# A change to a kernel

A Trainium2 kernel in Tile. Each change is traced through the code before it is run; then its result is given, and at the end why.

## The inputs

From the reference program:

~~~python
D_MODEL = 1024
BATCH = 1
SEQ = 1024
DEPTH = 2
EPS = 1e-6
ROPE_THETA = 10000.0
MASK_VALUE = -1e30
DN_HEADS = 4
DN_DK = 128
DN_DV = 128
DN_CONV = 4
DN_CHUNK = 64
SC_CHANNELS = 512
SC_CONV = 3
HG_HEADS = 4
HG_DK = 128
HG_DV = 128
HG_CHUNK = 64
SWA_PATTERNS = ((128, 1), (512, 4), (2048, 16))
SWA_HEADS = 4
SWA_DH = 128
FFN_HIDDEN = -(-8 * D_MODEL // (3 * 256)) * 256
DN_W = DN_HEADS * DN_DK
DN_VW = DN_HEADS * DN_DV
AB_SPLITS = (2 * DN_W + DN_VW, DN_VW, DN_HEADS, DN_HEADS, SC_CHANNELS, SC_CHANNELS, SC_CHANNELS)
AB_IN = sum(AB_SPLITS)
AB_OUT = DN_VW + SC_CHANNELS
HG_W = HG_HEADS * HG_DK
HG_VW = HG_HEADS * HG_DV
SWA_W = len(SWA_PATTERNS) * SWA_HEADS * SWA_DH
CD_SPLITS = (HG_W, HG_W, HG_VW, HG_VW, SWA_W, SWA_W, SWA_W)
CD_IN = sum(CD_SPLITS)
CD_OUT = HG_VW + SWA_HEADS * SWA_DH
N_EVEN = (DEPTH + 1) // 2
N_ODD = DEPTH // 2
kernel_name = 'hybrid_deltanet_shortconv_hgrn2_dilated_swa'
_drawn_inputs = setup_inputs
def setup_inputs(seed: int = 0) -> dict:
    key = jax.random.key(seed)
    keys = iter(jax.random.split(key, 24))
    f32 = jnp.float32
    def dense(shape, fan_in):
        return jax.random.normal(next(keys), shape, f32) * (fan_in ** -0.5)
    def gain(shape):
        return 1.0 + 0.02 * jax.random.normal(next(keys), shape, f32)
    x = jax.random.normal(next(keys), (BATCH, SEQ, D_MODEL), f32)
    norm_mix_g = gain((DEPTH, D_MODEL))
    norm_ffn_g = gain((DEPTH, D_MODEL))
    norm_final_g = gain((D_MODEL,))
    ab_w_in = dense((N_EVEN, D_MODEL, AB_IN), D_MODEL)
    dn_conv_w = dense((N_EVEN, DN_CONV, 2 * DN_W + DN_VW), DN_CONV)
    dn_a_log = jnp.log(jax.random.uniform(next(keys), (N_EVEN, DN_HEADS), f32, 1.0, 16.0))
    dt = jnp.exp(jax.random.uniform(next(keys), (N_EVEN, DN_HEADS), f32, math.log(1e-3), math.log(1e-1)))
    dn_dt_bias = dt + jnp.log(-jnp.expm1(-dt))
    dn_norm_g = gain((N_EVEN, DN_DV))
    sc_conv_w = dense((N_EVEN, SC_CONV, SC_CHANNELS), SC_CONV)
    ab_w_out = dense((N_EVEN, AB_OUT, D_MODEL), AB_OUT)
    cd_w_in = dense((N_ODD, D_MODEL, CD_IN), D_MODEL)
    hg_lower_bounds = 0.1 * jax.random.normal(next(keys), (N_ODD, HG_W), f32)
    hg_norm_g = gain((N_ODD, HG_DV))
    cd_w_out = dense((N_ODD, CD_OUT, D_MODEL), CD_OUT)
    ffn_w_gate = dense((DEPTH, D_MODEL, FFN_HIDDEN), D_MODEL)
    ffn_w_up = dense((DEPTH, D_MODEL, FFN_HIDDEN), D_MODEL)
    ffn_w_down = dense((DEPTH, FFN_HIDDEN, D_MODEL), FFN_HIDDEN)
    return {'x': x, 'norm_mix_g': norm_mix_g, 'norm_ffn_g': norm_ffn_g, 'norm_final_g': norm_final_g,
            'ab_w_in': ab_w_in, 'dn_conv_w': dn_conv_w, 'dn_a_log': dn_a_log, 'dn_dt_bias': dn_dt_bias,
            'dn_norm_g': dn_norm_g, 'sc_conv_w': sc_conv_w, 'ab_w_out': ab_w_out,
            'cd_w_in': cd_w_in, 'hg_lower_bounds': hg_lower_bounds, 'hg_norm_g': hg_norm_g,
            'cd_w_out': cd_w_out, 'ffn_w_gate': ffn_w_gate, 'ffn_w_up': ffn_w_up, 'ffn_w_down': ffn_w_down}
def setup_inputs(seed=0):
    import zlib
    import numpy as np
    out = dict(_drawn_inputs(seed))
    spreads = {}
    factors = {'norm_ffn_g': 3.262, 'norm_final_g': 2.998, 'dn_norm_g': 7.178, 'hg_norm_g': 8.0}
    for name, (base, spread) in spreads.items():
        noise = np.random.default_rng([zlib.crc32(name.encode()), seed]).standard_normal(out[name].shape)
        drawn = base * np.exp(spread * noise) if base else spread * noise
        out[name] = jnp.asarray(drawn.astype(out[name].dtype))
    for name, factor in factors.items():
        out[name] = (out[name] * factor).astype(out[name].dtype)
    return out
~~~

## The kernel

This version passes the check below. Parts that the changes do not touch are left out, as marked.

~~~python
from contextlib import ExitStack
import numpy as np
import concourse.bass as bass
import concourse.tile as tile
from concourse import mybir
from concourse._compat import with_exitstack
F32 = mybir.dt.float32
F32R = mybir.dt.float32r
I32 = mybir.dt.int32
AF = mybir.ActivationFunctionType
ALU = mybir.AluOpType
PSUM = bass.MemoryType.PSUM
DRAM = bass.MemoryType.DRAM
MULT, ADD, SUB, MAX, MIN = ALU.mult, ALU.add, ALU.subtract, ALU.max, ALU.min
P = 128
T_LEN = 1024
DM = 1024
KT = DM // P
NH = 2
HT = 512
ALL = slice(0, HT)
EPS = 1e-6
NEG = -1e30
NF = 22
# ... lines 25 to 31 stand in the diff
CX = 3 * P + P + 96
def weight_chunks():
    n = [("ab", j) for j in range(16)] + [("abg", j) for j in range(12)] + [("abo", j) for j in range(8)]
    n += [("cd", j) for j in range(52)] + [("cdo", j) for j in range(8)]
    for layer in range(2):
        n += [("g", layer, f) for f in range(NF)] + [("u", layer, f) for f in range(NF)]
    return {k: i for i, k in enumerate(n)}
W_AT = weight_chunks()
@with_exitstack
def hybrid_trunk_kernel(ctx: ExitStack, tc: tile.TileContext, x_t, w_all, w_down, w_ba, vecs, c_f, c_i, c_rope, out):
    nc = tc.nc
    V, S, G, T = nc.vector, nc.scalar, nc.gpsimd, nc.tensor
    dma = nc.sync.dma_start
# ... lines 45 to 55 left out
    dr = ctx.enter_context(pool("dr", space=DRAM))
# ... lines 57 to 69 left out
    def psg():
        return ps.tile([P, HT], F32, tag="g", name="psg", bufs=2)
    def psu():
        return ps.tile([P, HT], F32, tag="u", name="psu", bufs=3)
    def psm():
        return ps.tile([P, HT], F32, tag="m", name="psm", bufs=3)
    def split(hi, lo, src, eng=V):
        S.copy(hi, src)
# ... lines 78 to 80 left out
    def wload(*names):
        us = []
        for n in names:
            us.append(unit())
            raw = ring.tile([P, DM], F32, tag="raw", name="raw", bufs=2)
            dma(raw, w_all[W_AT[n]])
            split(us[-1][:, 0, :], us[-1][:, 1, :], raw)
        return us
    def wk(w, i):
        return tuple(w[i][:, z, :].rearrange("p (k c) -> p k c", k=KT) for z in range(2))
    def mm3(o, terms, first=True, last=True, **kw):
        n = len(terms)
        for i, (lh, ll, rh, rl) in enumerate(terms):
            T.matmul(o, lh, rh, start=first and i == 0, stop=False, **kw)
            T.matmul(o, lh, rl, start=False, stop=False, **kw)
            T.matmul(o, ll, rh, start=False, stop=last and i == n - 1, **kw)
    def hk(hn, z, k):
        return hn[k // KH][z][:, k % KH, :]
    def proj(w, hn, order=range(KT), o=None, first=True, last=True):
        o = psu() if o is None else o
        mm3(o, [(w[0][:, k, :], w[1][:, k, :], hk(hn, 0, k), hk(hn, 1, k)) for k in order], first, last)
        return o
    def quarter(pool_=None, name="hn"):
        p, n = (hnp, 8) if pool_ is None else (pool_, 6)
        return tuple(p.tile([P, KH, HT], F32R, tag="hn", name=name + "hl"[z], bufs=n) for z in range(2))
    hd = [[dr.tile([P, KT, HT], F32, name=f"hd{j}{i}") for i in range(NH)] for j in range(3)]
    cat = [[dr.tile([KT, P, HT], F32, name=f"cat{i}{j}") for j in range(NH)] for i in range(2)]
    class Trunk:
# ... lines 109 to 116 left out
        def begin(self, half, src, ds=range(KT)):
            self.h[half] = [self.hp.tile([P, KH, HT], F32, tag=f"h{half}{i}", name=f"h{half}{i}", bufs=1)
# ... lines 119 to 123 left out
        def at(self, half, d):
            return self.h[half][d // KH][:, d % KH, :]
        def piece(self, half, d, eng=None, cols=ALL, n=None, alone=True):
# ... lines 127 to 136 left out
            if n == KT - 1 and alone:
# ... lines 138 to 140 left out
        def rms(self, half, cols=ALL, between=lambda: None):
# ... lines 142 to 147 left out
            for i, x in enumerate(parts):
                for j in range(n):
                    T.matmul(st[:, j:j + 1], x[:, j * P:(j + 1) * P], onesn, start=i + j == 0,
# ... lines 151 to 157 left out
        def spread(self, r):
            n = r.shape[1]
            pb = psm()[:, 0:n * P]
            for j in range(n):
                T.transpose(pb[:, j * P:(j + 1) * P], r[:, j:j + 1].to_broadcast([P, P]), ident)
            return pb
        def save(self, half, d, dst):
            dma(dst[:, d, :], self.at(half, d))
        def scale(self, half, row, pb, ks=range(KT)):
# ... lines 167 to 169 left out
        def norm(self, half, row, dg=None):
            pb = self.spread(self.rms(half) if dg is None else dg)
            hn = [quarter(), quarter()]
            for k in range(KT):
                self.scale(half, row, pb, (k,))
                split(hk(hn, 0, k), hk(hn, 1, k), self.at(half, k))
            return hn
# ... lines 177 to 179 left out
    def norm_first(tr, row, dg):
        pb = tr.spread(dg)
        b11, b21 = quarter(), quarter()
        for i, q in enumerate((b11, b21)):
            for k in (0, 2):
                tr.scale(0, row, pb, range(i * KH + k, i * KH + k + 2))
                splits(q, tr.h[0][i], ((k, k + 2),))
        return b11, b21
    class Up:
        def __init__(self, layer, left):
            self.layer, self.left, self.n = layer, left, 0
            self.hid = dr.tile([NH, NF, P, HT], F32, name=f"hid{layer}")
            self.ts = dr.tile([4, NF // 2, P, HT], F32, name=f"ts{layer}")
            self.sums_d = dr.tile([4, P, ND], F32, name=f"sd{layer}")
            self.tiles, self.mid, self.blocks, self.block = {}, {}, 0, None
# ... lines 195 to 203 left out
        def take(self):
            self.n += 1
            i = self.n - 9
            return self.right.tile([P, 2, DM], F32R, tag=f"w{i % 6}", name="w", bufs=1) if i >= 0 and i % 6 < 2 else unit()
        def part(self, f, src, left, right, later=None, u=None):
            u = u or self.take()
            c = slice(0 if left else HT, DM)
            if later:
                S.copy(u[:, 0, c], src[:, c])
# ... lines 213 to 216 left out
        def named(self, f, u, left, right):
            v = u.rearrange("p z (k c) -> p z k c", k=KT)
            for i, n in enumerate((left, right)):
                if n:
                    self.units[f][n] = tuple(v[:, z, i * KH:(i + 1) * KH] for z in range(2))
# ... lines 222 to 237 left out
        def prod(self, o, f, name, b, first=True, last=True):
            w = self.units[f][name]
            mm3(o, [(w[0][:, k, :], w[1][:, k, :], b[0][:, k, :], b[1][:, k, :]) for k in range(KH)], first, last,
                skip_group_check=True)
        def p1(self, f, b):
            self.x[f] = psu()
# ... lines 244 to 247 left out
        def snap(self, f):
            g = self.g1[f] = self.gate()
            S.copy(g, self.x[f])
# ... lines 251 to 266 left out
        def p6(self, f, t2):
            self.prod(self.x[f], f, "s2", t2, first=False)
            s = self.u2[f] = self.kept(f < 3, "u2")
            S.copy(s, self.x[f])
        def p7(self, f, t3):
            self.prod(self.x[f], f, "s3", t3, first=False)
        def add22(self, f):
            c = self.c22[f] = self.kept(f >= 3, "c22")
            S.copy(c, self.x[f])
# ... lines 276 to 305 left out
        def combine(self, f):
# ... lines 307 to 316 left out
            for i, x in enumerate((t2, t3, h0)):
                dma(self.ts[i + 1, g], x)
        def block_load(self):
            if self.blocks < ND // SB:
                c = slice(self.blocks * SB, (self.blocks + 1) * SB)
# ... lines 322 to 324 left out
                self.blocks += 1
# ... lines 326 to 338 left out
        def run(self, tr, row, b11, b21, hx, close, left, right):
# ... lines 340 to 343 left out
            with tc.manual_schedule(engines={E.PE, E.DVE, E.Activation, E.Pool, E.SP}):
                self.p7(2, t3)
                for f in range(3, NF - 1):
                    self.pair(f, b11, b21, b22, t1, t2, t3, t4)
                self.last_pair(b11, b21, b22, t1, t2, t3, t4, hx)
            self.combine(NF - 1)
        def pair(self, f, b11, b21, b22, t1, t2, t3, t4):
# ... lines 351 to 389 left out
            self.p5(f, t1, psg())
# ... lines 391 to 394 left out
        def last_pair(self, b11, b21, b22, t1, t2, t3, t4, hx):
            f = NF - 1
            raws = []
# ... lines 398 to 403 left out
            def ask(i, raw):
                n = min(2, NF // 2 - 2 * i)
                raws.append((raw.rearrange("p (f t) -> p f t", f=2)[:, 0:n], n))
                dma(raws[-1][0], self.hid[0, 2 * i:2 * i + n].rearrange("f p t -> p f t"))
            def operand(p=None):
                raw, n = raws.pop(0)
                q = (p or hnp).tile([P, KH, HT], F32R, tag="hn", name="hidq", bufs=6 if p else 8)
# ... lines 411 to 448 left out
            self.p5(f, t1, psg())
# ... lines 450 to 457 left out
            x = self.bank = psu()
            for k in range(NF // 2):
                w, b = self.lead_w[k // 8], self.lead[k // 2]
                c = slice(k % 8 * P, k % 8 * P + P)
                mm3(x, [(w[:, 0, c], w[:, 1, c], b[:, k % 2, :], b[:, 2 + k % 2, :])], k == 0, k == NF // 2 - 1,
                    skip_group_check=True)
            self.end(f, t4, b22)
        def turn(self, tr, row, b11, b21, hx, close, left, right):
            def sub(eng, dst, x, y):
                eng.tensor_tensor(dst, x, y, op=SUB)
            xa = hx.tile([P, 2, DM], F32, tag="hn", name="xa", bufs=6)
            xu = hx.tile([P, 2, DM], F32R, tag="hn", name="xu", bufs=6)
            for i, kind in enumerate("gu"):
# ... lines 471 to 489 left out
            self.p2(0, b21, psg())
            pb = tr.spread(dg)
            self.p1(1, b11)
            self.p2(1, b21, psg())
# ... lines 494 to 498 left out
            lo, hi = slice(0, 2), slice(2, 4)
# ... lines 500 to 502 left out
            def comb(t, dst, x, y, between=lambda: None):
                for c in (lo, hi):
                    sub(V, dst[:, c, :], x[:, c, :], y[:, c, :])
# ... lines 506 to 595 left out
            q = p.tile([P, KH, HT], F32R, tag="hn", name="hidq", bufs=b)
# ... lines 597 to 600 left out
        def add(half, d, o, cols=ALL, done=True):
# ... lines 602 to 684 left out
    def mixer_ab(hn, rb, hp, tr, first, second, close, wba):
# ... lines 686 to 700 left out
        def lead(o, half, carry=None):
# ... lines 702 to 720 left out
        def ba_rows(half, bat):
            for tt in range(4):
                c = half * 32 + tt * 8
                T.matmul(sums[:, c:c + 8], bat[:, tt * P:(tt + 1) * P], sel, start=True, stop=True)
        early = {}
        os3 = [proj(wk(wqk, 0), hn[0]), proj(wk(wqk, 1), hn[0])]
        ob = ba_sum(0)
        r = tr.rms(0)
        os3.append(proj(wk(wvz, 0), hn[0], range(KH), last=False))
        pb = tr.spread(r)
        proj(wk(wvz, 0), hn[0], range(KH, KT), os3[2], first=False)
        second(0)
        S.copy(rb[0], pb)
        for which, o in enumerate(os3):
            early[0, which] = lead(o, 0)
        bat = ba_take(0, ob)
        early[0, 3] = proj(wk(wvz, 1), hn[0])
        ba_rows(0, bat)
        second(1)
        early[1, 0] = proj(wk(wqk, 0), hn[1])
        ob = ba_sum(1)
        second(2)
        early[1, 1] = proj(wk(wqk, 1), hn[1])
# ... lines 744 to 746 left out
        with ExitStack() as es:
# ... lines 748 to 755 left out
            def scalars():
                with ExitStack() as e2:
# ... lines 758 to 781 left out
                    yield
                    o = psm()
                    g2 = sca["g"].rearrange("p c h -> p (c h)")
                    T.matmul(o[:, 0:32], tri, g2, start=True, stop=True)
                    T.matmul(o[:, 32:64], ones, g2, start=True, stop=True)
# ... lines 787 to 789 left out
                    yield
                    o = psm()
                    T.transpose(o[:32, 0:P], sca["gc"].rearrange("p c h -> p (c h)"), ident)
# ... lines 793 to 802 left out
            def z_gate(h, half, w, o=None):
                o = o or proj(w, hn[half])
# ... lines 805 to 811 left out
            def short_conv(tick):
                def ticked(w, half):
                    o = psu()
                    for k in range(KT):
                        proj(w, hn[half], (k,), o, first=k == 0, last=k == KT - 1)
                        if k < KT - 1:
                            tick()
                    return o
                for hh in range(2):
                    wb = wload(("abg", 2 * hh), ("abg", 2 * hh + 1))
                    for i in range(2):
                        h = 2 * hh + i
                        w = wload(("abg", 4 + h), ("abg", 8 + h))
                        cs = fil.tile([P, 2 + T_LEN], F32, tag="cs", name="cs", bufs=1)
                        G.memset(cs[:, 0:2], 0.0)
                        for half in range(NH):
# ... lines 828 to 831 left out
                            tick()
# ... lines 833 to 842 left out
                            tick()
# ... lines 844 to 848 left out
                            tick()
            ea = es.enter_context(ExitStack())
            if True:
# ... lines 852 to 854 left out
                def conv_silu(h, which, w, half, carry, d):
                    xp = early.pop((h * 2 + half, which), None) or proj(w, hn[half])
# ... lines 857 to 872 left out
                def chunk_mats(h, half, kk, v):
# ... lines 874 to 878 left out
                    for i, (src, at0) in enumerate(((kk[:, 0, :], 0), (v, P), (kk[:, 1, :], None))):
                        o = psm()
                        for c in range(4):
                            T.transpose(o[:, c * P:(c + 1) * P], src[:, c * P:(c + 1) * P], ident)
                        if at0 is not None:
                            S.copy(cx[:, :, at0:at0 + P], o.rearrange("p (c d) -> p c d", c=4))
# ... lines 885 to 908 left out
                    for c2 in range(2):
                        o = psg()
                        for i in range(2):
                            c = c2 * 2 + i
                            T.matmul(o[:, i * 256:(i + 1) * 256].rearrange("p (a t) -> p a t", a=2),
# ... lines 914 to 922 left out
                    yield
                    o = psm()
                    for c in range(4):
                        T.transpose(o[:, c * P:(c + 1) * P], nn[:, c, :], ident)
# ... lines 927 to 941 left out
                for u in range(8):
                    h, half = divmod(u, 2)
                    if half == 0:
                        wqk, wvz = first if h == 0 else (wload(("ab", h), ("ab", 4 + h)),
                                                         wload(("ab", 8 + h), ("ab", 12 + h)))
# ... lines 947 to 958 left out
            def inverses():
# ... lines 960 to 974 left out
                with ExitStack() as e2:
# ... lines 976 to 982 left out
                    T.transpose(o[:32, 0:P], sca["bk"].rearrange("p c h -> p (c h)"), ident)
# ... lines 984 to 1013 left out
            def delta(yd, xd, load_al, load_cx):
# ... lines 1015 to 1028 left out
                def level1(c, lv):
                    yt, x64, e0 = yts[c % 2], x64s[c % 2], c * 4
                    for h in range(4):
                        for r in (0, 64):
                            T.matmul(lv[r:r + 32, h * 32:(h + 1) * 32], als[c][r + 32:r + 64, h, r:r + 32],
                                     yd[r + 32:r + 64, e0 + h, :], start=True, stop=True)
                    yield
# ... lines 1036 to 1044 left out
                def level2(c, lv):
                    yt, x64, z1 = yts[c % 2], x64s[c % 2], z1s.pop(c)
                    for h in range(4):
                        for r in (0, 64):
                            T.matmul(lv[r:r + 32, 256 + h * 32:256 + (h + 1) * 32], xd[r:r + 32, c * 4 + h, :],
                                     z1[r:r + 32, h, :], start=True, stop=True)
                    yield
# ... lines 1052 to 1057 left out
                def level3(c, lv):
                    al, yt = als.pop(c), yts[c % 2]
                    for h in range(4):
                        T.matmul(lv[0:64, 256 + h * 64:256 + (h + 1) * 64], al[64:128, h, 0:64],
                                 yt[64:128, h, 64:128], start=True, stop=True)
                    yield
                    z2 = z2s[c] = bp.tile([64, 4, 64], F32, tag="z2", name="z2", bufs=1)
                    S.copy(z2, lv[0:64, 256:512].rearrange("p (h t) -> p h t", h=4))
                    load_al(c + 3)
                def level4(c, lv):
                    yt, x64, z2 = yts[c % 2], x64s[c % 2], z2s.pop(c)
                    for h in range(4):
                        T.matmul(lv[0:64, h * 64:(h + 1) * 64], x64[:, h, :], z2[:, h, :], start=True, stop=True)
                    yield
# ... lines 1072 to 1075 left out
                def given(c):
                    kc, sp_ = kcs.pop(c), sts[c]
                    pk = psm()
                    for h in range(4):
                        T.matmul(pk[:, h * P:(h + 1) * P], kc[:, h, :], sp_[:, h, :], start=True, stop=True)
# ... lines 1081 to 1085 left out
                def values(c):
                    r = rhs.pop(c) if c else cxs[c][:, :, P:2 * P]
                    pu = psm()
                    for h in range(4):
                        T.matmul(pu[:, h * P:(h + 1) * P], ys[c][:, h, :], r[:, h, :], start=True, stop=True)
# ... lines 1091 to 1095 left out
                    S.copy(u, v4(pu))
                    uu[c] = u, u2
                def state(c):
                    cx, sp_, u2 = cxs[c], sts[c], uu[c][1]
                    p2 = psm()
                    for h in range(4):
                        T.matmul(p2[:, h * P:(h + 1) * P], cx[:, h, 0:P], u2[:, h, :], start=True, stop=True)
# ... lines 1103 to 1109 left out
                def outputs(c):
                    cx, sp_, u = cxs[c], sts[c], uu.pop(c)[0]
                    po = psm()
                    for h in range(4):
                        if c:
                            T.matmul(po[:, h * P:(h + 1) * P], cx[:, h, 3 * P:4 * P], sp_[:, h, :],
                                     start=True, stop=False)
                        T.matmul(po[:, h * P:(h + 1) * P], cx[:, h, 2 * P:3 * P], u[:, h, :], start=c == 0, stop=True)
                    load_cx(c + 3)
                    os_ = os_all[c] = bt("os")
                    V.tensor_copy(os_, v4(po))
                    oq = bt("oq", bufs=1)
                    S.activation(oq, v4(po), AF.Square)
                    ss = us[c] = bt("ss", [4])
                    V.tensor_reduce(ss, oq, axis=mybir.AxisListType.X, op=ADD)
                def gated(c):
                    half, cc = divmod(c, 4)
# ... lines 1127 to 1137 left out
                    for h in range(4):
                        T.transpose(o[:, h * P:(h + 1) * P], on[:, h, :], ident)
# ... lines 1140 to 1144 left out
                def levels(*fs):
                    fs = [(f, c) for f, c in fs if 0 <= c < 8]
                    if fs:
                        o = psg()
# ... lines 1149 to 1152 left out
                for c in range(-3, 8):
                    if c >= 1:
# ... lines 1155 to 1157 left out
                        yield 3
                    if c > -3:
# ... lines 1160 to 1162 left out
                        yield 3
# ... lines 1164 to 1168 left out
                    yield 3
                gated(6)
                yield 3
                yield 4
                gated(7)
            def small():
                yield 4
                step(8, 0)
                yield 12
                parts = inverses()
                yield 84
                yield from delta(*parts)
            work, left = small(), [0]
            def tick():
                left[0] -= 1
                if left[0] < 1:
                    left[0] = next(work, 1000)
            with tc.manual_schedule(engines={mybir.EngineType.PE}):
                left[0] = next(work)
                short_conv(tick)
                for _ in work:
# ... lines 1190 to 1196 stand in the diff
        with ExitStack() as es:
            def tl(tag, shape=(HT,), bufs=1):
                return wp.tile([P] + list(shape), F32, tag=tag, name=tag, bufs=bufs)
            def hl(tag, shape=(HT,), bufs=1):
# ... lines 1201 to 1216 stand in the diff
            raw = vec[:, R_LB:R_LB + 4]
            V.tensor_tensor(e, raw, raw, op=SUB)
            S.activation(e, e, AF.Exp)
            V.reciprocal(s2, e)
            V.tensor_tensor(e, e, s2, op=MULT)
            V.tensor_tensor(lb, e, e, op=SUB)
            V.tensor_scalar(omlb, lb, -1.0, 1.0, op0=MULT, op1=ADD)
            rmask = hl("rmask")
            dma(rmask, c_f[:, C_RM:C_END])
# ... lines 1226 to 1246 stand in the diff
                    tick(1)
                    o = proj(wk(w, 1), hn[half])
# ... lines 1249 to 1254 stand in the diff
                kk = hl("kk", bufs=2)
                t = hl("t", bufs=1)
                S.activation(t, b, AF.Exp, scale=-1.0)
                V.tensor_scalar(b, t, 1.0, None, op0=ADD)
                V.reciprocal(b, b)
                V.scalar_tensor_tensor(kk, t, omlb[:, h:h + 1], b, op0=MULT, op1=MULT)
                S.activation(t, b, AF.Ln, scale=omlb[:, h:h + 1], bias=lb[:, h:h + 1])
                V.tensor_tensor_scan(b, rmask, t, 0.0, op0=MULT, op1=ADD)
                def decayed(bs):
                    n = HT // (2 * bs)
# ... lines 1265 to 1271 stand in the diff
                    if bs > 1:
                        V.tensor_tensor(mb[:, :, 0, :], ref, bb[:, :, 0, :], op=SUB)
                        S.activation(m, m, AF.Exp)
                        V.tensor_tensor(mb[:, :, 0, :], mb[:, :, 0, :], kb[:, :, 0, :], op=MULT)
                    else:
                        S.activation(mb[:, :, 1, :], mb[:, :, 1, :], AF.Exp)
                        G.tensor_copy(mb[:, :, 0, :], kb[:, :, 0, :])
                    V.tensor_tensor(mb[:, :, 1, :], mb[:, :, 1, :], qb[:, :, 1, :], op=MULT)
                    return m
                def blocks(od, a, x):
                    for c in range(4):
                        for r in range(4):
                            z = slice(c * P + r * 32, c * P + (r + 1) * 32)
                            T.matmul(od[r * 32:(r + 1) * 32, c * 32:(c + 1) * 32], a[:, z], x[:, z],
# ... lines 1286 to 1325 stand in the diff
                V.tensor_tensor(q, q, t, op=MULT)
                ebl = hl("ebl", (4,), 2)
                V.tensor_copy(ebl, c4(t)[:, :, P - 1])
# ... lines 1329 to 1354 stand in the diff
                    if c < 3:
                        d = st[:, c, :]
                    else:
                        d = states[h] = carry
                    if before[c] is None:
                        V.tensor_copy(d, oc)
                    else:
                        V.scalar_tensor_tensor(d, before[c], ebl[:, c:c + 1], oc, op0=MULT, op1=ADD)
# ... lines 1363 to 1369 stand in the diff
                                 start=False, stop=True)
                os_ = hl("e4", (4, P), 3)
                V.tensor_copy(os_, c4(po))
                oq = hl("e4", (4, P), 3)
                S.activation(oq, c4(po), AF.Square)
                ss = hl("ss", (4,), 2)
                V.tensor_reduce(ss, oq, axis=mybir.AxisListType.X, op=ADD)
                V.tensor_scalar(ss, ss, 1.0 / P, 4 * EPS, op0=MULT, op1=ADD)
                rr = hl("rr", (4,), 2)
                G.tensor_tensor(rr, ss, mhalf[:, 0:4], op=ALU.pow)
                V.tensor_tensor(os_, os_, rr[:, :, None].to_broadcast([P, 4, P]), op=MULT)
                yield
                yield
                o = psg()
                for c in range(4):
                    T.transpose(o[:, c * P:(c + 1) * P], os_[:, c, :], ident)
                go = hl("e4", (4, P), 3)
                V.tensor_scalar(go, c4(o), vec[:, R_HGG:R_HGG + 1], 0.5, op0=MULT, op1=MULT)
                dma(scr_g[half, h].rearrange("p (c t) -> p c t", c=4), go)
                yield
            def hgrn_gates():
                ws = [wload(("cd", 12 + 2 * i), ("cd", 13 + 2 * i)) for i in range(2)]
                for half in range(NH):
                    for h in range(4):
                        oc = hl("e4", bufs=3)
                        dma(oc, scr_g[half, h])
                        xg = hl("e4", bufs=3)
                        S.activation(xg, proj(wk(ws[h // 2], h % 2), hn[half]), AF.Tanh, scale=0.5)
                        V.scalar_tensor_tensor(xg, xg, 1.0, oc, op0=ADD, op1=MULT)
                        dma(catd[half][h], xg)
                        yield
            def in_order(p, half, ap):
                if p == 0:
                    return ap[:, half * HT:(half + 1) * HT]
# ... lines 1404 to 1411 stand in the diff
                    mm3(o, [(hk(hn[tt // 4], 0, k)[:, t], hk(hn[tt // 4], 1, k)[:, t], v[k // 2][:, 0, k % 2],
                             v[k // 2][:, 1, k % 2]) for k in ks], ks[0] == 0, ks[-1] == KT - 1)
                def put(tt, o):
                    vs = tl("sw", bufs=2)
                    S.copy(vs, o)
                    dma(scr_v[p, tt * P:(tt + 1) * P, :], vs)
                for tts in ((0, 1, 2), (3,), (4,), (5, 6, 7)):
                    os_ = [psu() for _ in tts]
                    for ks in ((range(0, 2), range(2, 4), range(4, 6), range(6, 8)) if len(tts) > 1 else (range(KT),)):
                        for tt, o in zip(tts, os_):
                            part(o, tt, ks)
                        tick(0.75 if len(tts) > 1 else 1)
                    for tt, o in zip(tts, os_):
                        put(tt, o)
            def swa_qk(h, p, tick):
                w = wload(("cd", 16 + p * 4 + h), ("cd", 28 + p * 4 + h))
                r = (None, 4, 16)[p]
                qk = [tl("q", (T_LEN,), 2), tl("k", (T_LEN,), 2)]
                for half in range(NH):
                    s = slice(half * HT, (half + 1) * HT)
                    for i, z in enumerate(qk):
                        o = proj(wk(w, i), hn[half])
                        sw = tl("sw", bufs=2)
                        S.copy(sw[0:64], o[64:128])
                        S.copy(sw[64:128], o[0:64])
# ... lines 1437 to 1442 left out
                        tick(1)
                return qk
            def values(h, p):
                vp = tl("vp", (8, P), 2)
                sv = scr_v[p][:, h * P:(h + 1) * P]
# ... lines 1448 to 1461 left out
            class Attend:
                def __init__(self, h, p, q, k, vp):
                    self.h, self.p, self.q, self.k, self.vp = h, p, q, k, vp
                    self.tiles = [1 + ((p == 0 and j > 0) or (p == 1 and j % 2 == 1)) for j in range(8)]
                    self.sc, self.pt, self.po = {}, {}, None
                    self.st = tl("stat", (8, 2), 3)
                def blocks(self, n):
                    a = 0
                    for j in (2 * n, 2 * n + 1):
                        m = self.tiles[j]
                        yield j, j % 4, m, slice(a, a + m * P)
                        a += m * P
                def scores(self, n):
# ... lines 1475 to 1477 left out
                    for j, jj, m, z in self.blocks(n):
                        T.matmul(o[:, z], self.q[:, j * P:(j + 1) * P], self.k[:, (j - m + 1) * P:(j + 1) * P],
                                 start=True, stop=True)
                    s = self.sc[n] = tl("sc", bufs=2)
                    for j, jj, m, z in self.blocks(n):
# ... lines 1483 to 1486 left out
                def short_scores(self):
                    o = psm()
                    for j in range(8):
                        for e in range(2):
                            t = slice(j * P + e * 64, j * P + e * 64 + 64)
                            c = (j ^ e) * 64
                            T.matmul(o[e * 64:(e + 1) * 64, c:c + 64], self.q[:, t], self.k[:, t],
                                     start=True, stop=True, tile_position=(0, e * 64))
                    s = self.sc = tl("sc", bufs=2)
                    for j in range(8):
                        z = slice(j * 64, (j + 1) * 64)
# ... lines 1498 to 1500 left out
                def short_flip(self, n):
                    o = psm()
                    for i in range(2):
                        T.transpose(o[:, i * P:(i + 1) * P], self.sc[:, (n + i) * P:(n + i + 1) * P], ident)
                    for i in range(2):
                        pt = self.pt[n + i] = diag[i]
                        copy, z = (V.tensor_copy if i else S.copy), o[:, i * P:(i + 1) * P]
                        copy(pt[0:64, 0:256].rearrange("p (a t) -> p a t", t=64)[:, 0::3],
                             z[0:64].rearrange("p (a t) -> p a t", t=64))
                        copy(pt[64:128, 128:192], z[64:128, 0:64])
                        copy(pt[64:128, 64:128], z[64:128, 64:128])
                def flip(self, n):
# ... lines 1513 to 1516 left out
                    for j, jj, m, z in self.blocks(n):
                        for i in range(z.start, z.stop, P):
                            T.transpose(o[:, i:i + P], s[:, i:i + P], ident)
                    pt = self.pt[n] = tl("pt", bufs=2)
                    (V.tensor_copy if n % 2 else S.copy)(pt[:, 0:z.stop], o[:, 0:z.stop])
# ... lines 1522 to 1528 left out
                def output(self, n):
                    pt = self.pt.pop(n)
                    if n % 2 == 0:
                        self.po = psm()
                    po = self.po
                    for j, jj, m, z in self.blocks(n):
                        for i in range(m):
                            T.matmul(po[:, jj * P:(jj + 1) * P], pt[:, z.start + i * P:z.start + (i + 1) * P],
# ... lines 1537 to 1541 left out
                    S.copy(ol[:, :, 0:P], po.rearrange("p (j d) -> p j d", j=4))
# ... lines 1543 to 1561 left out
            def combine(h, g, ol, sums):
# ... lines 1563 to 1569 left out
                yield
# ... lines 1571 to 1588 left out
                yield
                yield
                o = psu()
                for j in range(4):
                    T.transpose(o[:, j * P:(j + 1) * P], t[0][:, j, 0:P], ident)
                go = tl("sw", bufs=2)
                S.copy(go, o)
                dma(catd[g][4 + h], go)
            done_c, have_c, have_v = [0], [0], [0]
            def chain():
# ... lines 1599 to 1605 stand in the diff
            ready, late, diag = [], [], []
            def local():
                line = [None, None]
                while True:
                    nxt = None
                    if ready:
# ... lines 1612 to 1625 left out
                    yield
# ... lines 1627 to 1629 left out
            def tick(cost):
                acc[0] += cost
                if acc[0] >= 1:
                    acc[0] -= 1
                    next(loc)
                    next(hg_chain, None)
            def feed_hgrn():
# ... lines 1637 to 1648 stand in the diff
                    wp = es.enter_context(pool("swa", side="right"))
                    rope = tl("rope", (2, T_LEN))
                    dma(rope, c_rope)
# ... lines 1652 to 1661 stand in the diff
                    ready.append([Attend(h, p, q, k, values(h, p)), 0])
                    feed_hgrn()
            gates = hgrn_gates()
            while done_c[0] < 8:
                next(hg_chain, None)
            for _ in gates:
                tick(1)
            while ready or busy[0]:
# ... lines 1670 to 1676 left out
    hn = [[quarter(), quarter()] for _ in range(NH)]
    rb = [hp.tile([P, HT], F32, name=f"rb{half}") for half in range(NH)]
    def scaled_in(half, d):
        x, g = tr.at(half, d), vec[:, R_MIX + d:R_MIX + d + 1]
        hi, lo = hk(hn[half], 0, d), hk(hn[half], 1, d)
        S.activation(hi, x, AF.Copy, scale=g)
        V.scalar_tensor_tensor(lo, x, g, hi.bitcast(F32), op0=MULT, op1=SUB)
    def second(step, r=[]):
        if step < 2:
            for d in range(KH * step, KH * step + KH):
                scaled_in(1, d)
            if step:
                squares(1, range(KT))
        elif step == 2:
            r.append(tr.rms(1))
        else:
            S.copy(rb[1], tr.spread(r.pop()))
# ... lines 1694 to 1709 left out
    tr.load(0, x_t[0], range(4, KT))
    dma(cf[:, 0:P], c_f[:, 0:P])
    wraw, wba = hp.tile([P, KT, 8], F32, name="wba_raw"), hp.tile([P, KT, 32], F32, name="wba")
# ... lines 1713 to 1724 left out
    for d in range(4, KT):
# ... lines 1726 to 1730 left out
    V.tensor_tensor(wba[:, :, 0:8], wraw, vec[:, R_MIX:R_MIX + KT, None].to_broadcast([P, KT, 8]), op=MULT)
    squares(0, range(5, KT))
    residual = x_t
    def finish(half, dg):
        pb = tr.spread(dg)
        for k in range(KT):
            tr.scale(half, R_FIN, pb, (k,))
            if k % 2:
                dma(out[half, k - 1:k + 1].rearrange("k p t -> p k t"), tr.h[half][k // KH][:, k % KH - 1:k % KH + 1, :])
    def gain(half, d, cols=ALL):
        h = tr.at(half, d)[:, cols]
        S.activation(h, h, AF.Copy, scale=vec[:, R_FIN + d:R_FIN + d + 1])
    def scaled(half, cols, pb):
        for a, b in ((0, 4), (4, 6), (6, 8)):
            h = tr.h[half][a // KH][:, a % KH:a % KH + b - a, cols]
            V.tensor_tensor(h, h, pb[:, None, :].to_broadcast([P, b - a, pb.shape[1]]), op=MULT)
            dma(out[half, a:b, :, cols].rearrange("k p t -> p k t"), h)
    for layer in range(2):
        if layer == 0:
            mixer_ab(hn, rb, hp, tr, first, second, es.close, wba)
        else:
# ... lines 1752 to 1754 left out
            mixer_cd(hn, hp, lambda: hn.append(tr.norm(1, R_MIX + KT, dg1)), es.close)
        es = ExitStack()
        tr = Trunk(es)
        row = R_FFN + layer * KT
        for half in range(NH):
            steps = out_proj(("abo", "cdo")[layer], cat[layer][half], tr, residual[half],
                             (4, 5, 6, 7, 0, 1, 2, 3), half, hp)
            for d, _ in enumerate(steps):
# ... lines 1763 to 1775 left out
        with ExitStack() as fes:
# ... lines 1777 to 1780 left out
            def after(half, d, cols):
                with tc.high_priority(offset=100):
                    tr.piece(half, d, cols=cols, n=(d + half * KH) % KT, alone=half == 1)
# ... lines 1784 to 1787 left out
            def step(q):
                if q == 0:
                    nxt.append(tr.rms(0))
                if q == 1:
                    if layer == 0:
                        nxt.append(tr.norm(0, R_MIX + KT, nxt.pop()))
# ... lines 1794 to 1797 left out
        hn, residual = nxt, hd[1]
    es.close()
def shape_constants():
# ... lines 1801 to 1813 left out
    for n, b in enumerate(LV_SMALL):
        ci[:, n, :] = (s // (2 * b) == t // (2 * b)) & (s % (2 * b) < b) & (t % (2 * b) >= b)
    inv = (10000.0 ** (-np.arange(64) * 2.0 / P)).astype(np.float32)
    ang = np.arange(T_LEN, dtype=np.float32)[None, :] * inv[:, None]
    c, sn = np.cos(ang.astype(np.float64)), np.sin(ang.astype(np.float64))
    rope = np.zeros((P, 2, T_LEN), np.float32)
# ... lines 1820 to 1822 left out
def laid_out(i):
    def cols(w, n):
        return w.reshape(KT, P, n, P).transpose(2, 1, 0, 3).reshape(n, P, DM)
    ab, cd = i["ab_w_in"][0], i["cd_w_in"][0]
    cd = cols(cd, 52)
    for n, m in VGROUPS:
        cd[n:n + m] = cd[n:n + m].reshape(m, P, m, KT // m, P).transpose(2, 1, 3, 0, 4).reshape(m, P, DM)
    blocks = [cols(ab[:, :2048], 16), cols(ab[:, 2056:], 12), cols(i["ab_w_out"][0], 8),
              cd, cols(i["cd_w_out"][0], 8)]
    for layer in range(2):
        blocks += [cols(i["ffn_w_gate"][layer], NF), cols(i["ffn_w_up"][layer], NF)]
    w_all = np.concatenate(blocks, axis=0)
# ... lines 1835 to 1837 left out
    x_t = np.ascontiguousarray(i["x"][0].reshape(NH, HT, KT, P).transpose(0, 3, 2, 1))
    w_ba = np.ascontiguousarray(ab[:, 2048:2056].reshape(KT, P, 8).transpose(1, 0, 2))
# ... lines 1840 to 1843 left out
    vecs = np.concatenate([rows.T, np.broadcast_to(adt, (P, 8))], axis=1)
    return [x_t, w_all, w_down, w_ba, np.ascontiguousarray(vecs)] + shape_constants()
def kernel(**inputs):
# ... lines 1847 to 1851 left out
    for i, a in enumerate(laid_out({k: np.asarray(v) for k, v in inputs.items()})):
        arrays[f"in_{i}_dram"] = a
        args.append(nc.dram_tensor(f"in_{i}_dram", a.shape, mybir.dt.from_np(a.dtype), kind="ExternalInput").ap())
    args.append(nc.dram_tensor("out_0_dram", (NH, KT, P, HT), F32, kind="ExternalOutput").ap())
# ... lines 1856 to 1859 left out
    return np.ascontiguousarray(o.transpose(0, 3, 1, 2)).reshape(1, T_LEN, DM)
~~~

## The check

Each version is built for the chip and then run in the instruction-level simulator with its race detector on. The run must end, and the outputs must be finite and agree with the reference within bounds. A version can fail by a data race, a semaphore race, a deadlock, NaN or inf, wrong values, a read of memory that it has not written, or a refusal by the build. The simulator fills memory that was never written with NaN and refuses most reads of bytes that still belong to an earlier tile. Tile gives a tile its slot at its first write; tiles of one tag take their slots in the order in which the code first writes them, while other ready work may be reordered; a deadlock over slots is found when the kernel is built.

## Change 1, to the kernel above

~~~diff
--- before.py
+++ after.py
@@ -25,7 +25,7 @@
 KH = KT // 2
 ND = 4 * (NF // 2) * P
 SB = 256
-VGROUPS = ((8, 2), (10, 2), (40, 4), (44, 4), (48, 4))
+VGROUPS = ((8, 4), (40, 4), (44, 4), (48, 4))
 R_MIX, R_FFN, R_FIN, R_CONV, R_SC, R_DNG, R_HGG, R_LB, R_ADT, R_END = 0, 16, 32, 40, 88, 100, 101, 102, 106, 114
 C_ID, C_DIA, C_SEL, C_SWA, C_SW2, C_TRI, C_DM, C_RM, C_END = 0, 128, 160, 168, 424, 552, 680, 808, 1320
 LV_SMALL = (1, 2, 4, 8, 16)
@@ -1190,7 +1190,7 @@
                     pass
     def mixer_cd(hn, hp, second, close):
         catd = cat[1]
-        scr_v = dr.tile([3, T_LEN, HT], F32, name="scr_v")
+        scr_v = dr.tile([4, T_LEN, HT], F32, name="scr_v")
         scr_o = dr.tile([4, 2, T_LEN, 132], F32, name="scr_o")
         scr_g = dr.tile([NH, 4, P, HT], F32, name="scr_g")
         SCALE = P ** -0.5
@@ -1201,16 +1201,6 @@
                 return hp.tile([P] + list(shape), F32, tag=tag, name=tag, bufs=bufs)
             def c4(ap):
                 return ap.rearrange("p (c t) -> p c t", c=4)
-            def v_rows(w, tick, dst, tts=range(8)):
-                v = [u.rearrange("p z (k e) -> p z k e", k=KH) for u in w]
-                for tt in tts:
-                    half, j = divmod(tt, 4)
-                    o = psu()
-                    t = slice(j * P, (j + 1) * P)
-                    mm3(o[:, 0:256], [(hk(hn[half], 0, k)[:, t], hk(hn[half], 1, k)[:, t], v[k // KH][:, 0, k % KH],
-                                       v[k // KH][:, 1, k % KH]) for k in range(KT)])
-                    dst(tt, o[:, 0:256])
-                    tick(0.5)
             lb, omlb = hl("lb", (4,)), hl("omlb", (4,))
             es2 = hl("lbe", (8,))
             e, s2 = es2[:, 0:4], es2[:, 4:8]
@@ -1226,21 +1216,12 @@
             attn = hl("attn", (4, P))
             G.memset(attn, 0.0)
             st, carry = hl("st", (3, P)), hl("carry", (P,))
-            vts, raws = {}, {}
-            def hgrn_v(pair, w, tick, tts=range(8)):
-                def put(tt, o):
-                    half, j = divmod(tt, 4)
-                    if j == 0:
-                        vts[pair, half] = hl(f"vt{half}", (4, 256))
-                    S.copy(vts[pair, half][:, j, :], o)
-                v_rows(w, tick, put, tts)
+            raws = {}
             def hgrn_w(h):
                 return wload(("cd", 4 + h), ("cd", h))
-            def hgrn_vw(pair):
-                return wload(("cd", 8 + pair * 2), ("cd", 9 + pair * 2))
             def hgrn_fq(h, w, tick, halves=range(NH)):
                 for half in halves:
-                    b, q = raws[h, half] = hl("b", bufs=3), hl("q", bufs=3)
+                    b, q = hl("b", bufs=4), hl("q", bufs=4)
                     o = proj(wk(w, 0), hn[half])
                     with tc.high_priority(offset=200):
                         V.tensor_scalar(b, o, -44.0, None, op0=MAX)
@@ -1249,6 +1230,7 @@
                     S.activation(q, o, AF.Tanh, scale=0.5)
                     with tc.high_priority(offset=200):
                         V.scalar_tensor_tensor(q, q, 1.0, o, op0=ADD, op1=MULT)
+                    raws[h, half] = b, q
                     tick(1)
             def hgrn(h, half, states):
                 b, q = raws[h, half]
@@ -1265,7 +1247,7 @@
                     def v4(ap):
                         return ap.rearrange("p (n a j) -> p n a j", a=2, j=bs)
                     bb, kb, qb = v4(b), v4(kk), v4(q)
-                    m = hl("m", bufs=3)
+                    m = hl("m", bufs=3) if bs < 64 else hl("e4", (4, P), 3).rearrange("p c t -> p (c t)")
                     mb = v4(m)
                     ref = bb[:, :, 0, bs - 1:bs].to_broadcast([P, n, bs])
                     V.tensor_tensor(mb[:, :, 1, :], bb[:, :, 1, :], ref, op=SUB)
@@ -1286,40 +1268,43 @@
                                      start=True, stop=True, tile_position=(0, r * 32))
                 def take(lev, od):
                     V.copy_predicated(ac, ci[:, lev, None, :].to_broadcast([P, 4, 32]), c4(od))
-                ms = [decayed(1), decayed(2)]
+                ms = [decayed(1), decayed(2), decayed(4)]
                 yield
                 yield
                 ac = hl("ac", (4, 32))
                 od = psg()
                 blocks(od[:, 0:P], kk, q)
-                for i in range(2):
-                    blocks(od[:, (i + 1) * P:(i + 2) * P], ms[i], ms[i])
+                for i, m in enumerate(ms):
+                    blocks(od[:, (i + 1) * P:(i + 2) * P], m, m)
                 V.tensor_tensor(ac, c4(od[:, 0:P]), dia32[:, None, :].to_broadcast([P, 4, 32]), op=MULT)
-                for i in range(2):
+                for i in range(3):
                     take(i, od[:, (i + 1) * P:(i + 2) * P])
-                ms = [decayed(4), decayed(8)]
+                ms = [decayed(8), decayed(16), decayed(32), decayed(64)]
+                yield
                 yield
                 od = psg()
                 for i in range(2):
                     blocks(od[:, i * P:(i + 1) * P], ms[i], ms[i])
-                for i in range(2):
-                    take(i + 2, od[:, i * P:(i + 1) * P])
-                ms = [decayed(16), decayed(32)]
-                yield
-                od = psg()
-                blocks(od[:, 0:P], ms[0], ms[0])
-                m = ms[1]
+                m = ms[2]
                 for c in range(4):
                     for r in (0, 64):
-                        T.matmul(od[r:r + 32, P + c * 32:P + (c + 1) * 32], m[:, c * P + r:c * P + r + 32],
+                        T.matmul(od[r:r + 32, 2 * P + c * 32:2 * P + (c + 1) * 32], m[:, c * P + r:c * P + r + 32],
                                  m[:, c * P + r + 32:c * P + r + 64], start=True, stop=True, tile_position=(0, r))
-                take(4, od[:, 0:P])
+                m = ms[3]
+                for c in range(4):
+                    r, z = c % 2 * 64, 3 * P + c // 2 * 64
+                    T.matmul(od[r:r + 64, z:z + 64], m[:, c * P:c * P + 64], m[:, c * P + 64:(c + 1) * P],
+                             start=True, stop=True, tile_position=(0, r))
+                for i in range(2):
+                    take(i + 3, od[:, i * P:(i + 1) * P])
                 for r in (0, 64):
-                    S.copy(attn[r:r + 32, :, r + 32:r + 64], c4(od[r:r + 32, P:2 * P]))
+                    S.copy(attn[r:r + 32, :, r + 32:r + 64], c4(od[r:r + 32, 2 * P:3 * P]))
+                for r in range(2):
+                    S.copy(attn[0:64, r::2, 64:128],
+                           od[r * 64:(r + 1) * 64, 3 * P:4 * P].rearrange("p (c t) -> p c t", c=2))
                 for r in range(4):
                     z = slice(r * 32, (r + 1) * 32)
                     G.tensor_copy(attn[z, :, z], ac[z])
-                m = decayed(64)
                 b3 = c4(b)
                 t = hl("t", bufs=1)
                 S.activation(t, b, AF.Exp)
@@ -1329,26 +1314,21 @@
                 V.tensor_tensor(b3, b3[:, :, P - 1:P].to_broadcast([P, 4, P]), b3, op=SUB)
                 S.activation(b, b, AF.Exp)
                 V.tensor_tensor(kk, kk, b, op=MULT)
+                while not have_v[0]:
+                    yield
+                vt = hl("vt", (4, P), 2)
+                dma(vt, scr_v[3, half * HT:(half + 1) * HT, h * P:(h + 1) * P].rearrange("(c i) d -> i c d", i=P))
                 yield
-                od = psg()
-                for c in range(4):
-                    r, z = c % 2 * 64, c // 2 * 64
-                    T.matmul(od[r:r + 64, z:z + 64], m[:, c * P:c * P + 64], m[:, c * P + 64:(c + 1) * P],
-                             start=True, stop=True, tile_position=(0, r))
-                for r in range(2):
-                    S.copy(attn[0:64, r::2, 64:128], od[r * 64:(r + 1) * 64, 0:P].rearrange("p (c t) -> p c t", c=2))
                 kt = hl("e4", (4, P), 3)
                 o = psg()
                 for c in range(4):
                     T.transpose(o[:, c * P:(c + 1) * P], kk[:, c * P:(c + 1) * P], ident)
                 S.copy(kt, c4(o))
                 yield
-                vt = vts[h // 2, half]
-                hv = slice(h % 2 * P, h % 2 * P + P)
                 last = half == NH - 1
                 o = psg()
                 for c in range(4 - last):
-                    T.matmul(o[:, c * P:(c + 1) * P], kt[:, c, :], vt[:, c, hv], start=True, stop=True)
+                    T.matmul(o[:, c * P:(c + 1) * P], kt[:, c, :], vt[:, c, :], start=True, stop=True)
                 before = [states.get(h)] + [st[:, c, :] for c in range(3)]
                 for c in range(4 - last):
                     oc = o[:, c * P:(c + 1) * P]
@@ -1363,7 +1343,7 @@
                 yield
                 po = psg()
                 for c in range(4):
-                    T.matmul(po[:, c * P:(c + 1) * P], attn[:, c, :], vt[:, c, hv],
+                    T.matmul(po[:, c * P:(c + 1) * P], attn[:, c, :], vt[:, c, :],
                              start=True, stop=before[c] is None)
                     if before[c] is not None:
                         T.matmul(po[:, c * P:(c + 1) * P], q[:, c * P:(c + 1) * P], before[c],
@@ -1404,8 +1384,8 @@
                 if p == 1:
                     return ap.rearrange("p (r i) -> p i r", r=4)[:, half * P:(half + 1) * P, :]
                 return ap.rearrange("p (r i) -> p i r", r=16)[:, half * 32:(half + 1) * 32, :]
-            def swa_v(p, tick):
-                w = wload(*(("cd", 40 + p * 4 + i) for i in range(4)))
+            def v_rows(p, tick):
+                w = wload(*(("cd", (8 if p == 3 else 40 + p * 4) + i) for i in range(4)))
                 v = [u.rearrange("p z (k e) -> p z k e", k=2) for u in w]
                 def part(o, tt, ks):
                     t = slice(tt % 4 * P, tt % 4 * P + P)
@@ -1599,7 +1579,7 @@
                 states = {}
                 for u in range(8):
                     h, half = divmod(u, 2)
-                    while have_c[0] <= h or have_v[0] <= h // 2:
+                    while (h, half) not in raws:
                         yield
                     yield from hgrn(h, half, states)
                     done_c[0] = u + 1
@@ -1637,12 +1617,10 @@
                 if have_c[0] < 4 and done_c[0] >= 2 * have_c[0] - 1:
                     hgrn_fq(have_c[0], hgrn_w(have_c[0]), tick)
                     have_c[0] += 1
-                if have_v[0] < 2 and done_c[0] >= 4 * have_v[0]:
-                    hgrn_v(have_v[0], hgrn_vw(have_v[0]), tick)
-                    have_v[0] += 1
-            wf, wv = hgrn_w(0), hgrn_vw(0)
+            wf = [hgrn_w(h) for h in range(2)]
             for half in range(NH):
-                hgrn_fq(0, wf, tick, (half,))
+                for h in range(2):
+                    hgrn_fq(h, wf[h], tick, (half,))
                 if half == 0:
                     second()
                     close()
@@ -1652,10 +1630,11 @@
                     for i in range(2):
                         diag.append(tl(f"dp{i}", (256,)))
                         G.memset(diag[i], 0.0)
-                hgrn_v(0, wv, tick, range(half * 4, half * 4 + 4))
-            have_c[0] = have_v[0] = 1
+            have_c[0] = 2
+            v_rows(3, tick)
+            have_v[0] = 1
             for p in (1, 2, 0):
-                swa_v(p, tick)
+                v_rows(p, tick)
                 feed_hgrn()
                 for h in range(4):
                     q, k = swa_qk(h, p, tick)
~~~

### Trace

1. The hunks in order.
 - `VGROUPS`: host layout of `cd[8:12]`, from two groups of 2 to one of 4.
 - `scr_v`: DRAM, 3 planes to 4.
 - The old `v_rows` (256 columns, psu) is removed.
 - `hgrn_v`, `hgrn_vw` and `vts` are removed. Tags `b` and `q` go from 3 to 4 slots, and `raws[h, half]` is set after the last write of q.
 - `decayed`: the bs=64 tile moves from tag `m` to tag `e4`.
 - The level batches of `hgrn` become 1,2,4 and 8,16,32,64, with one `od` bank per batch.
 - `vt` becomes a DMA load from `scr_v[3]`, behind `while not have_v[0]`.
 - The state and output matmuls index `vt[:, c, :]`.
 - `swa_v` becomes `v_rows(p, tick)`, with `p == 3` reading units 8..11.
 - `chain` waits on `raws`. `feed_hgrn` loses its V half. The start runs two heads per half, then `v_rows(3, tick)`.

2. Host layout. Does (8,4) match the reader? `cd[8:12]` is reshaped to (b=4, p, g=4, k2=2, c=128) and transposed by (2,1,3,0,4) to [g][p][k2, b, c]. Unit g thus holds k = 2g and 2g+1, each with 4·128 = 512 columns. The reader uses `"p z (k e) -> p z k e", k=2` and `v[k // 2][:, 0, k % 2]`, so k=5 gives unit 2, row 1. CD_SPLITS starts with 512, 512, 512, so blocks 8..11 are the HGRN values. The groups at 40, 44 and 48 are untouched. The layouts agree.

3. Rows of `scr_v[3]`. `put` writes `scr_v[p, tt * P:(tt + 1) * P, :]` for tt over (0,1,2),(3),(4),(5,6,7), which is all 1024 rows in token order, since `t` is `tt % 4 * P` of `hn[tt // 4]`. Both `hn` halves exist, because `second()` ran at half 0. The read takes rows half·512 to half·512+511 and columns h·128 to h·128+127, rearranged with i=128 to [128, 4, 128]. This matches `vt` and the old `vts[...][:, c, hv]`. Can the read precede the write? `have_v[0] = 1` stands after `v_rows(3, tick)`, so all eight stores are traced before any load, and `scr_v` is a pool tile whose accesses Tile tracks. `vs` comes from `wp`, opened at half 0. Closed.

4. Early start of the chain. `while (h, half) not in raws` lets `hgrn(0, 0)` begin at the `tick(1)` right after `raws[0, 0]` is set, before `second()` and `close()`. What does it read? Among others b, q, `omlb`, `lb`, `rmask`, `attn`, `ci`, `dia32` and hl tiles from `hp`. The names bound in visible lines are bound above, `hp` is a parameter, and `wp` is not used in `hgrn`. The chain runs 1, 2, 3, ... segments and reaches `have_v`, where it yields. `have_v` is bound before `chain` runs. `raws` is set only after both b and q have been written, so no half-made pair is taken.

5. Slots of b and q. First writes go (0,0) s0, (1,0) s1, (0,1) s2, (1,1) s3, while consumption goes (0,0),(0,1),(1,0),(1,1). Can a refill need a slot whose user is not traced yet? `done_c[0] >= 2 * have_c[0] - 1` with have_c=2 needs three units done: (0,0),(0,1),(1,0). Then (2,0) and (2,1) take two of the slots of these three units, whose readers are all traced. With have_c=3, five must be done; only (2,1) then still holds a slot whose readers are not all traced, so (3,0) and (3,1) can take two whose readers are. No cycle.

6. Does the Python loop `while done_c[0] < 8` end? Only `feed_hgrn` fills heads 2 and 3. Each unit has 10 yields: 2, 2, one after the vt load, one after kt, one before `po`, two after the power, one at the end. After `have_v`, each p gives 8 ticks in `v_rows` (3+1+1+3) and 16 in four `swa_qk`, 72 in all, with 15 feeds. Unit 0 is then past four yields. Three units are done after about 27 ticks and five after about 47, and a feed comes every four ticks or so. have_c therefore reaches 4 well before the end, and the last loop would drain any rest.

7. Tag `m` (3 slots) and tag `e4` (3). Batch one holds 1,2,4. `blocks` reads all three before `decayed(8)` is traced, so 8,16,32 reuse them. bs=64 takes `e4`; its view `"p c t -> p (c t)"` is a contiguous 512, with n = 512/128 = 4. Per unit the e4 order is m64, kt, os_, oq, go. oq takes the slot after os_ and go follows. Each earlier occupant's last reader (od matmul, state matmul, reduce, transposes, the DMA of go to `scr_g`) is traced before the reuse. At the next unit m64 can need os_, oq or go, all finished in code. `hgrn_gates` starts after done_c is 8.

8. PSUM columns. First `od`: kk·q at 0:128, levels at 128, 256, 384, ending at 512, exactly one bank. Second: 8 and 16 at 0:256; bs=32 at `2 * P + c * 32`, up to 384; bs=64 at z = 384 + (c // 2)·64, up to 512. Could a `start=True` damage a neighbour? The Trainium skill's PSUM page says it clears bits, not data, and every product here is one matmul with start and stop, so nothing is lost. `take(i)` covers levels 0,1,2 and `take(i + 3)` levels 3,4, which are bs = 1,2,4,8,16 as in `LV_SMALL`.

9. Reads of the second bank. The bs=32 copy reads partitions 0:32 and 64:96 of 2P:3P, the rows written. The bs=64 copy reads `od[r * 64:(r + 1) * 64, 3 * P:4 * P]` with c=2; column group j of row block r is c = r + 2j, matching `attn[0:64, r::2, 64:128]`. S and V both read this bank. The PSUM page warns that such reads collide, and the language's bank tracker serializes two engines within a tensor.

10. Operand values. `decayed(64)` now runs before `S.activation(t, b, AF.Exp)`, `q *= t`, the rewrite of b, and `kk *= b`, as it did before. It needs the same unscaled b, kk and q, so the numbers match. `attn` writes still lie between the previous unit's `po` matmuls and this unit's.

11. Space. `vt0` and `vt1` were 4 KiB each and go (−8 KiB). b and q add 2 KiB each and `vt` 2 × 2 KiB (+8 KiB). The net in `hp` is zero. The weight units live at the start remain four. `unit()` is left out, but four live units was already the demand of `swa_v`.

12. PSUM tag `u`: `v_rows(3)` holds three, while `ready` is empty and the chain uses `psg` only, so nothing else asks for a `u` bank there. The HGRN matmuls take `vt` in F32, as before.

13. Weighing. No fault was found. The riskiest new access is the `vt` load from `scr_v[3]`, closed by `while not have_v[0]` together with `have_v[0] = 1` after all the stores. The remaining doubt is in left-out lines (`unit`, pool construction). The forecast is that the version will pass.

Verdict before the run: it passes the check (chance of passing: 88 in 100).

### Result

The version passed the check. It also gave the right result on a Trainium2 chip.

## Why change 1 passed

A near version read memory that it had not written, or went out of bounds:

~~~text
RuntimeError: Attempt to read data for sbuf tensor q_9337 (id: 1089) accessed memory that's potentially conflicting with
  - hidq_8714 (line 596, id: 1004)
  - hidq_8751 (line 596, id: 1009)
~~~

From that version to this one:

~~~diff
--- before.py
+++ after.py
@@ -1222,5 +1222,5 @@
             def hgrn_fq(h, w, tick, halves=range(NH)):
                 for half in halves:
-                    b, q = raws[h, half] = hl("b", bufs=4), hl("q", bufs=4)
+                    b, q = hl("b", bufs=4), hl("q", bufs=4)
                     o = proj(wk(w, 0), hn[half])
                     with tc.high_priority(offset=200):
@@ -1231,4 +1231,5 @@
                     with tc.high_priority(offset=200):
                         V.scalar_tensor_tensor(q, q, 1.0, o, op0=ADD, op1=MULT)
+                    raws[h, half] = b, q
                     tick(1)
             def hgrn(h, half, states):
~~~

The change makes the HGRN chain start on `while (h, half) not in raws`, so the moment of the `raws` entry decides when `hgrn` may be traced. Inside `hgrn_fq` a `tick(1)` stands between the write of `b` and the write of `q`, and `tick` calls `next(hg_chain, None)`. For head 0, half 0 that tick would already enter `hgrn(0, 0)`, whose first segment runs `decayed(1)` and reads `q` through `qb`. `raws[h, half] = b, q`, placed after the `scalar_tensor_tensor` that finishes `q`, keeps the chain yielding until both tiles are written.

The near version set `raws[h, half]` in the line that creates the tiles. Its message fits exactly: a read of `q_9337` touched memory that still conflicted with two `hidq` tiles, because `q` had no write yet in the traced order. The message does not name the reading instruction; the multiply by `qb` in `decayed` is the likely one. The rule, from the task's stated behaviour of Tile and the simulator, is that a tile takes its slot at its first write and most reads of bytes that still belong to an earlier tile are refused. The old guard, `have_c[0] <= h`, was raised only after `hgrn_fq` had returned, which protected the same tick.

The trace in hindsight. Step 4 decided it: "`raws` is set only after both b and q have been written" is the line the near version lacked, although the step did not spell out the `tick(1)` between the two writes. Step 13 called the `vt` load "the riskiest new access"; the near version's run shows the `q` handover to be a proven breaking point. The recounts hold: 10 yields per unit, 8 ticks per `v_rows`, 72 ticks from `v_rows` and `swa_qk` with 15 feeds, a net of zero bytes in step 11. Step 6's "72 in all" leaves out the eight ticks inside `hgrn_fq` when `feed_hgrn` fills heads 2 and 3, which only helps its conclusion. Steps 6 and 11 leaned partly on left-out lines (`swa_qk`, `unit`). The pass settles the open doubts about weight units and pool space, and the chip gave the right result too.

To carry over. When a generator's guard changes from a counter raised after a producer returns to a dictionary entry set inside it, list every `tick` between the tiles' creation and their last write, and check that the entry is set only after that write.
